# A change to a kernel

A Trainium2 kernel in Tile for eight cores. Each change is traced through the code before it is run; then its result is given, and at the end why.

## The inputs

From the reference program:

~~~python
D_MODEL = 1024
BATCH = 1
SEQ = 512
DEPTH = 1
CHUNK = 64
Q_BLOCK = 128
HEAD_DIM = 64
ROT_DIM = HEAD_DIM // 4
ROPE_THETA = 500000.0
RMS_EPS = 1e-6
A_HEADS = 4
A_QK_DIM = HEAD_DIM
A_V_DIM = 2 * HEAD_DIM
A_WIDTH = A_HEADS * A_V_DIM
B_HEADS = 8
B_QK_DIM = HEAD_DIM
B_LATENT = 128
B_OUT_DIM = HEAD_DIM
B_WIDTH = B_HEADS * B_OUT_DIM
IDX_HEADS = 8
IDX_DIM = 64
IDX_TOPK_MAX = 256
MIX_WIDTH = A_WIDTH + B_WIDTH
IN_SIZES = (A_HEADS * A_QK_DIM, A_HEADS * A_QK_DIM, A_HEADS * A_QK_DIM, A_HEADS * A_QK_DIM,
            A_HEADS * A_V_DIM,
            B_HEADS * B_QK_DIM, B_QK_DIM, B_LATENT, IDX_HEADS * IDX_DIM, IDX_DIM, IDX_HEADS)
N_IN = sum(IN_SIZES)
N_EXPERTS = 32
TOP_K = 4
D_FF = D_MODEL
SWIGLU_LIMIT = 7.0
SWIGLU_ALPHA = 1.702
EXPERT_BLOCK = 256
kernel_name = "hybrid_diffattn_dsa_moe_block"
_drawn_inputs = setup_float32
def setup_float32(seed: int = 0) -> dict:
    key = jax.random.key(0)
    ks = jax.random.split(key, 24)
    def nrm(k, shape, scale):
        return jax.random.normal(k, shape, jnp.float32) * scale
    D = D_MODEL
    return {
        "x": nrm(ks[0], (BATCH, SEQ, D), 1.0),
        "c": nrm(ks[1], (BATCH, D), 1.0),
        "norm1_g": 1.0 + nrm(ks[2], (DEPTH, D), 0.02),
        "norm2_g": 1.0 + nrm(ks[3], (DEPTH, D), 0.02),
        "w_ada": nrm(ks[4], (DEPTH, D, 6 * D), D ** -0.5),
        "b_ada": nrm(ks[5], (DEPTH, 6 * D), 0.02),
        "w_in": nrm(ks[6], (DEPTH, D, N_IN), D ** -0.5),
        "w_out": nrm(ks[7], (DEPTH, MIX_WIDTH, D), MIX_WIDTH ** -0.5),
        "a_q_norm_g": 1.0 + nrm(ks[8], (DEPTH, A_QK_DIM), 0.02),
        "a_k_norm_g": 1.0 + nrm(ks[9], (DEPTH, A_QK_DIM), 0.02),
        "a_lambda": nrm(ks[10], (DEPTH, 4, A_QK_DIM), 0.1),
        "a_sub_g": 1.0 + nrm(ks[11], (DEPTH, A_V_DIM), 0.02),
        "b_q_norm_g": 1.0 + nrm(ks[12], (DEPTH, B_QK_DIM), 0.02),
        "b_k_norm_g": 1.0 + nrm(ks[13], (DEPTH, B_QK_DIM), 0.02),
        "b_kv_norm_g": 1.0 + nrm(ks[14], (DEPTH, B_LATENT), 0.02),
        "b_w_uv": nrm(ks[15], (DEPTH, B_HEADS, B_LATENT, B_OUT_DIM), B_LATENT ** -0.5),
        "router_w": nrm(ks[16], (DEPTH, D, N_EXPERTS), D ** -0.5),
        "router_b": nrm(ks[17], (DEPTH, N_EXPERTS), 0.01),
        "w_gate": nrm(ks[18], (DEPTH, N_EXPERTS, D, D_FF), D ** -0.5),
        "b_gate": nrm(ks[19], (DEPTH, N_EXPERTS, D_FF), 0.01),
        "w_up": nrm(ks[20], (DEPTH, N_EXPERTS, D, D_FF), D ** -0.5),
        "b_up": nrm(ks[21], (DEPTH, N_EXPERTS, D_FF), 0.01),
        "w_down": nrm(ks[22], (DEPTH, N_EXPERTS, D_FF, D), D_FF ** -0.5),
        "b_down": nrm(ks[23], (DEPTH, N_EXPERTS, D), 0.01),
    }
def setup_float32(seed=0):
    import zlib
    import numpy as np
    out = dict(_drawn_inputs(seed))
    spreads = {}
    factors = {'a_q_norm_g': 5.706,
     'a_k_norm_g': 6.586,
     'b_q_norm_g': 8.0,
     'b_k_norm_g': 8.0,
     'b_kv_norm_g': 4.006,
     'router_b': 3.878,
     'b_gate': 28.45,
     'b_up': 35.23,
     'b_down': 31.874,
     'norm2_g': 2.901,
     'a_sub_g': 6.411}
    for name, (base, spread) in spreads.items():
        noise = np.random.default_rng([zlib.crc32(name.encode()), seed]).standard_normal(out[name].shape)
        drawn = base * np.exp(spread * noise) if base else spread * noise
        out[name] = __import__('jax').numpy.asarray(drawn.astype(out[name].dtype))
    for name, factor in factors.items():
        out[name] = (out[name] * factor).astype(out[name].dtype)
    return out
def setup_inputs():
    return {k: jnp.asarray(v).astype(jnp.bfloat16) for k, v in setup_float32(0).items()}
~~~

## The kernel

This version passes the check below. Parts that the changes do not touch are left out, as marked.

~~~python
import math
import numpy as np
import ml_dtypes
import concourse.bass as bass
import concourse.tile as tile
from concourse import mybir
BF = mybir.dt.bfloat16
F16 = mybir.dt.float16
F32 = mybir.dt.float32
I32 = mybir.dt.int32
AF = mybir.ActivationFunctionType
OP = mybir.AluOpType
AX = mybir.AxisListType
GROUPS = [list(range(8))]
EPS = 1e-6
NEG = -1.0e9
def input_shard_spec():
    s8 = ("core_a", "core_b", "hbm")
    return {
        "x": (None, s8, None),
        "w_ada": (None, None, s8),
        "b_ada": (None, s8),
# ... lines 23 to 32 left out
    pos = np.arange(512, dtype=np.float64)
# ... lines 34 to 75 left out
def kernel(tc, ins, outs):
# ... lines 77 to 85 left out
    V, S, T, P, Y = nc.vector, nc.scalar, nc.tensor, nc.gpsimd, nc.sync
    mm = T.matmul
    def bc(ap, n):
        return ap.unsqueeze(2).to_broadcast([ap.shape[0], ap.shape[1], n])
    def bm(ap, n):
        return ap.unsqueeze(1).to_broadcast([ap.shape[0], n, ap.shape[1]])
    def allgather(dst, src, pattern, stream=None):
        with tc.collective(replica_groups=GROUPS, shared_outs=[dst], sems=1, stream=stream) as cc:
            (r,) = cc.sems
            cc.remote_dma_broadcast_einops(dst, src, remote_sem=r, repeat=pattern)
            trig = cc.last_trigger
            cc.wait_inc(r, 16, acquire=[dst])
        return trig
    def alltoall(dst, src, pattern, stream=None):
        with tc.collective(replica_groups=GROUPS, shared_outs=[dst], sems=1, stream=stream) as cc:
            (r,) = cc.sems
            cc.remote_dma_broadcast_einops(dst, src, remote_sem=r, rearrange=pattern)
            cc.wait_inc(r, 16, acquire=[dst])
    ENG = mybir.EngineType
    SYNC = mybir.DependencyInfo(mybir.DependencyClass.Sync, mybir.DependencyReason.DATA)
    def after(load, other):
        tc.add_manual_dep(load.ins, other.ins.name, SYNC, reason="the send goes first")
    RING = 12
    with tc.sbuf_pool(name="cst", bufs=1) as cp, tc.sbuf_pool(name="ring", bufs=RING) as rp, \
            tc.psum_pool(name="ps", bufs=8) as pp, tc.sbuf_pool(name="late", bufs=1) as pl:
        def bank(dt=F32, n=512):
            return pp.tile([128, n], dt, name="bank", tag="bank")
        def view(ps, n):
            return ps[:, 0:64 * n].rearrange("p (c t) -> p c t", t=64)
        def unit():
            return rp.tile([128, 8, 512], BF, name="u", tag="u")
        pid = Y.partition_id()
        pc = cp.tile([128, 314], F32, name="pc")
        mrow = cp.tile([1, 512], BF, name="mrow")
        c16 = cp.tile([128, 256], F16, name="c16")
        cbf = cp.tile([128, 640], BF, name="cbf")
        id16, rot16 = c16[:, 0:128], c16[:, 128:256]
        idb, blkb, upb, repb = cbf[:, 0:128], cbf[:, 128:256], cbf[:, 256:384], (cbf[:, 384:512], cbf[:, 512:640])
        ctab, stab, mcol, sel, idf = pc[:, 0:64], pc[:, 64:128], pc[:, 128:132], pc[:, 132:136], pc[:, 136:264]
        anti, want = pc[0:49, 264:313], pc[0:1, 313:314]
        onesb = cp.tile([128, 128], BF, name="onesb")
        epst = cp.tile([128, 1], F32, name="epst")
        modall = cp.tile([128, 8, 6], F32, name="modall")
        ebias = cp.tile([128, 96], F32, name="ebias")
        x1T = cp.tile([128, 8, 64], F32, name="x1T")
        md = modall[:].rearrange("p r f -> p (r f)")
        hall = cp.tile([128, 8, 8, 64], BF, name="hall")
        gall = cp.tile([32, 8, 64], F32, name="gall")
        h2 = pl.tile([128, 8, 64], F32, name="h2")
        h2h = pl.tile([128, 8, 64], F16, name="h2h")
        h2l = pl.tile([128, 8, 64], F16, name="h2l")
        h2b = pl.tile([128, 8, 64], BF, name="h2b")
        lgs = pl.tile([64, 4, 32], F32, name="lgs")
        v8r = pl.tile([64, 8], F32, name="v8r")
        nm = pl.tile([64, 4], F32, name="nm")
        gown = pl.tile([32, 64], F32, name="gown")
        rows2 = pl.tile([96, 128], BF, name="rows2")
        rotf = cp.tile([128, 128], F32, name="rotf")
        rw = pl.tile([128, 8, 32], BF, name="rw")
        rb = pl.tile([1, 32], BF, name="rb")
        dum = pl.tile([128, 1], F32, name="dum")
        dall = pl.tile([128, 8, 1], F32, name="dall")
        def rsq(dst, src, inv_n, tmp):
            S.activation(tmp, src, AF.Ln, bias=epst[:src.shape[0], :], scale=inv_n)
            S.activation(dst, tmp, AF.Exp, scale=-0.5)
        units = {}
        wgv = ins["w_gate"][0].rearrange("e (k p) n -> e p k n", p=128)
        wuvv = ins["w_up"][0].rearrange("e (k p) n -> e p k n", p=128)
        wdv = ins["w_down"][0].rearrange("e (k p) n -> e p k n", p=128)
        order = []
        def ghalf(e, hf):
            order.append(("g", e, hf))
            order.append(("u", e, hf))
# ... lines 159 to 164 left out
        def load_unit(dep=None):
            kind, e, hf = key = order.pop(0)
            u = unit()
            src = {"g": wgv, "u": wuvv, "d": wdv}[kind]
            i = Y.dma_start(out=u[:], in_=src[e, :, :, 512 * hf:512 * hf + 512])
            if dep is not None:
                after(i, dep)
            units[key] = u
        wrk = {ENG.PE, ENG.Activation, ENG.DVE, ENG.SP}
        with tc.manual_schedule(engines=wrk), tc.sbuf_pool(name="pa", bufs=1) as pa, tc.sbuf_pool(name="pw", bufs=1) as pw:
            xt = pa.tile([64, 1024], BF, name="xt")
            rowc = pa.tile([8, 128], BF, name="rowc")
            rows1 = pa.tile([22, 128], BF, name="rows1")
            rows3 = pa.tile([6, 128], BF, name="rows3")
            wuv = pa.tile([128, 8, 64], BF, name="wuv")
            lamv = pa.tile([128, 256], BF, name="lamv")
            def rowsof(ap, n):
                return ap.rearrange("o (r q) -> (o r) q", q=n)
            S.preload_act_table_set("natural_log_exp_and_others")
# ... lines 184 to 186 left out
            zrow = pa.tile([1, 256], BF, name="zrow")
# ... lines 188 to 192 left out
            def adav(k):
                u = ada[0 if k < 4 else 1][:].rearrange("p a b -> p (a b)")
                return u[:, (k % 4) * 768:(k % 4) * 768 + 768]
            def ldada(g_):
                Y.dma_start(out=ada[g_][:].rearrange("p a b -> p (a b)")[:, 0:3072].rearrange("p (k n) -> p k n", n=768),
                            in_=wav[:, 4 * g_:4 * g_ + 4, :])
# ... lines 199 to 211 left out
            wv_ = ins["w_in"][0].rearrange("(k p) n -> p k n", p=128)
            def ld(dst, lo, hi, dep=None):
                i = Y.dma_start(out=dst, in_=wv_[:, :, lo:hi])
                if dep is not None:
                    after(i, dep)
# ... lines 217 to 219 left out
            Y.dma_start(out=mrow[:], in_=mrd[bass.ds(pid, 1), :])
            def warm(n, dep=None):
                ps = bank()
                for i in range(n):
                    w_ = mm(ps[:], lhsT=idb, rhs=cbf[:, 0:512], start=True, stop=True)
                    if dep is not None and i == 0:
                        after(w_, dep)
            tp = bank(BF)
            T.transpose(tp[:, 0:8], rowc[:], idb[0:8, 0:8])
            csl = pa.tile([128, 8], F32, name="csl")
            sl = pa.tile([128, 8], F32, name="sl")
            sl2 = pa.tile([128, 8], F32, name="sl2")
            shl = pa.tile([128, 8, 2], F16, name="shl")
# ... lines 233 to 242 left out
            xr = pa.tile([64, 1024], F32, name="xr")
            ssx = pa.tile([64, 1], F32, name="ssx")
            rx = pa.tile([64, 4], F32, name="rx")
# ... lines 246 to 259 left out
            cols = cp.tile([128, 28], F32, name="cols")
# ... lines 261 to 264 left out
            mown = pa.tile([128, 6], F32, name="mown")
# ... lines 266 to 282 left out
            gq = pa.tile([128, 4], F32, name="gq")
            V.tensor_scalar(gq[:], cols[:, 22:26], 0.125, None, OP.mult)
            gsub = pa.tile([128, 1], F32, name="gsub")
            V.tensor_scalar(gsub[:], cols[:, 26:27], 0.8, None, OP.mult)
            gkv = cols[:, 27:28]
            idf2 = pa.tile([128, 64], F32, name="idf2")
            V.tensor_tensor(idf2[:], repb[0][:, 0:64], repb[1][:, 0:64], OP.add)
            ikp = pa.tile([128, 2, 64], F16, name="ikp")
            qih = pa.tile([128, 4, 128], F16, name="qih")
            qil = pa.tile([128, 4, 128], F16, name="qil")
            qbd = pa.tile([128, 8, 128], F16, name="qbd")
            qbl = pa.tile([128, 8, 128], F16, name="qbl")
# ... lines 295 to 298 left out
            blkf = pa.tile([128, 128], F32, name="blkf")
            V.tensor_copy(blkf[:], blkb)
            onesf = pa.tile([128, 1], F32, name="onesf")
            V.memset(onesf[:], 1.0)
            ikall = pa.tile([128, 2, 8, 64], F16, name="ikall")
            kall = pa.tile([128, 10, 8, 64], F16, name="kall")
            vall = pa.tile([128, 5, 8, 64], F16, name="vall")
            kp = pa.tile([128, 10, 64], F16, name="kp")
            vp = pa.tile([128, 5, 64], F16, name="vp")
            g1c = pa.tile([128, 8], F32, name="g1c")
            V.scalar_tensor_tensor(g1c[:], md[:, 8:16], 1.0, n1g, OP.add, OP.mult)
            hT = [pa.tile([128, 4, 64], F32, name="hT%d" % i) for i in range(2)]
            hhi = [pa.tile([128, 4, 64], F16, name="hhi%d" % i) for i in range(2)]
            hlo = [pa.tile([128, 4, 64], F16, name="hlo%d" % i) for i in range(2)]
# ... lines 313 to 319 left out
            V.tensor_tensor(hlo[1][:], hT[1][:], hhi[1][:], OP.subtract)
            def proj(dst, w, col, m, hs):
                n = len(hs) * 8
                i = 0
                for h in hs:
                    for k in range(8):
                        mm(dst, lhsT=w[:, k, col:col + m], rhs=h[k // 4][:, k % 4, :], start=(i == 0), stop=(i == n - 1))
                        i += 1
            def ropemm(raw, nch):
                rp_ = bank()
                mm(rp_[:, 0:nch * 64], lhsT=rotf[:], rhs=raw, start=True, stop=True)
                return view(rp_, nch)
            def sbuf(ps, nch, eng=None):
                raw = pw.tile([128, nch, 64], F32, name="raw%d" % nch)
                S.copy(raw[:], view(ps, nch))
                return raw[:]
            def sumsq(ps, nch, ones, dt=F32):
                sq = pw.tile([128, 5 if dt == F32 else 8, 64], dt, name="sq%d" % (dt == F32), tag="sq%d" % (dt == F32))
                S.activation(sq[:, 0:nch], ps, AF.Square)
                ss = bank()
                mm(ss[:, 0:nch * 64], lhsT=ones, rhs=sq[:, 0:nch], start=True, stop=True)
                return view(ss, nch)
            def rstd(ssv, nch, inv_n):
                ln = pw.tile([128, 5, 64], F32, name="ln")
                rs = pw.tile([128, 5, 64], F32, name="rs")
                rsq(rs[:, 0:nch], ssv, inv_n, ln[:, 0:nch])
                return rs
# ... lines 347 to 352 left out
            i1 = pa.tile([128, 64], F32, name="i1")
            i2 = pa.tile([128, 64], F32, name="i2")
# ... lines 355 to 383 left out
            t1 = pw.tile([128, 5, 64], F32, name="t1")
            t2 = pw.tile([128, 5, 64], F32, name="t2")
# ... lines 386 to 392 left out
            wsel = pa.tile([128, 4], F32, name="wsel")
# ... lines 394 to 397 left out
            wdg = pa.tile([128, 4, 64], F32, name="wdg")
# ... lines 399 to 401 left out
            rels = {}
            def halves(ap, h):
                return ap.rearrange("p (r h t) -> p r h t", h=2, t=32)[:, :, h, :]
            def sc_qk(j):
                ps = bank()
                for i, (a, b) in enumerate(((qih, 0), (qih, 1), (qil, 0))):
                    mm(ps[:], lhsT=a[:, j, :], rhs=ikall[:, b], start=(i == 0), stop=(i == 2))
                rels[j] = pw.tile([128, 512], F32, name="rel%d" % j, tag="rel%d" % j)
                S.activation(rels[j][:], ps[:], AF.Relu)
            def sc_w(j):
                for h in range(2):
                    mm(sph[64 * h:64 * h + 64, :], lhsT=wdg[:, j, :], rhs=halves(rels[j][:], h), start=False, stop=(j == 3))
            mm(sph, lhsT=onesb[0:1, :], rhs=halves(mrow[:], 0), start=True, stop=False)
            sqk = pw.tile([128, 512], F32, name="sqk", tag="rel3")[:, 0:320].rearrange("p (c t) -> p c t", t=64)
# ... lines 416 to 424 left out
            kn = pw.tile([128, 5, 64], F32, name="kn")
# ... lines 426 to 432 left out
            t1 = pw.tile([128, 5, 64], F32, name="t1")
            t2 = pw.tile([128, 5, 64], F32, name="t2")
# ... lines 435 to 444 left out
            sc0 = pa.tile([128, 256], F32, name="sc0")
            S.copy(sc0[:], sph)
            ROUNDS = 11
            wka = pa.tile([128, 256], F32, name="wka")
            wkb = pa.tile([128, 256], F32, name="wkb")
            selb = pa.tile([128, 256], BF, name="selb")
            lst = pa.tile([128, 8 * ROUNDS], F32, name="lst")
            lts = pa.tile([49, 128], F32, name="lts")
            mgd = pa.tile([128, 49], F32, name="mgd")
            thr = pa.tile([128, 1], F32, name="thr")
            cnt = pa.tile([128, 1], F32, name="cnt")
            bad = pa.tile([1, 1], I32, name="bad")
            fulla, fullb = xr[:, 0:512], xr[:, 512:1024]
            def topk():
                cur = sph
                for r in range(ROUNDS):
                    v8 = lst[:, 8 * r:8 * r + 8]
                    yield V.max(v8, cur)
                    nxt = wka if r % 2 == 0 else wkb
                    if r < ROUNDS - 1:
                        yield V.match_replace(nxt[:], v8, cur, -3.0e38)
                    cur = nxt[:]
            def topk_end1():
                lt = bank()
                T.transpose(lt[0:49, 0:128], lst[:, 39:88], idf)
                V.tensor_copy(lts[:, 0:64], lt[0:49, 64:128])
                V.tensor_copy(lts[:, 64:128], lt[0:49, 0:64])
            def topk_end1b():
                rv = bank()
                mm(rv[:, 0:49], lhsT=lts[:], rhs=anti, start=True, stop=True)
                V.tensor_tensor(mgd[:], rv[:, 0:49], lst[:, 39:88], OP.min)
                V.tensor_reduce(thr[:], mgd[:], AX.X, OP.max)
                V.tensor_scalar(thr[:], thr[:], 0.5 * NEG, None, OP.max)
                V.tensor_scalar(wka[:], sc0[:], thr[:, 0:1], 0.0, OP.is_ge, OP.add, accum_out=cnt[:])
            def topk_end2():
                tot = bank()
                mm(tot[0:1, 0:1], lhsT=cnt[:], rhs=onesf[:], start=True, stop=True)
                V.tensor_scalar(selb[:], sc0[:], thr[:, 0:1], NEG, OP.is_lt, OP.mult)
                V.tensor_scalar(bad[:], tot[0:1, 0:1], want, None, OP.not_equal)
# ... lines 484 to 503 left out
            def step(n):
                for _ in range(n):
                    i = next(tk, None)
                    if i is not None:
                        last[0] = i
            def qproj(u, cs, ps):
                for c in cs:
                    proj(view(ps, 4)[:, c, :], u, 128 * c, 128, both)
            def qfin1(gi, psq, rs):
                kn = pw.tile([128, 512], F32, name="qkn%d" % (gi // 2), tag="rel%d" % (gi // 2))[:, 0:256].rearrange("p (c t) -> p c t", t=64)
                V.scalar_tensor_tensor(kn, psq, gq[:, gi:gi + 1], rs[:, 0:4], OP.mult, OP.mult)
                t1 = pw.tile([128, 512], F32, name="qt%d" % (gi // 2), tag="rel%d" % (2 + gi // 2))[:, 0:256].rearrange("p (c t) -> p c t", t=64)
                P.tensor_tensor(t1, kn, bm(ctab, 4), OP.mult)
                return t1, ropemm(kn, 4)
            def qfin2(half, t1, rpv):
                t2 = pw.tile([128, 4, 64], F32, name="qu%d" % half, tag="qu")
                V.tensor_tensor(t2[:], rpv, bm(stab, 4), OP.mult)
                P.tensor_tensor(t1, t1, t2[:], OP.add)
                for hf in range(2):
                    pr, cr = slice(64 * hf, 64 * hf + 64), slice(64 * hf, 64 * hf + 64)
                    S.copy(qbd[pr, 4 * half:4 * half + 4, cr], t1[pr])
                    P.tensor_tensor(qbl[pr, 4 * half:4 * half + 4, cr], t1[pr], qbd[pr, 4 * half:4 * half + 4, cr], OP.subtract)
# ... lines 526 to 552 left out
            lp = pa.tile([128, 2, 64], F32, name="lp")
            l2 = pa.tile([128, 2], F32, name="l2")
            neglam = pa.tile([128, 1], F32, name="neglam")
            lv = lamv[:].rearrange("p (a b d) -> p a b d", a=2, b=2)
            wuvs = pa.tile([128, 512], F16, name="wuvs")
# ... lines 558 to 564 left out
            vtok = pa.tile([128, 4, 512], F16, name="vtok")
            vb = pa.tile([128, 4, 512], F16, name="vb")
            g2c = pa.tile([128, 8], F32, name="g2c")
            P.tensor_scalar(g2c[:], md[:, 32:40], 1.0, None, OP.add)
            P.tensor_tensor(g2c[:], g2c[:], n2g, OP.mult)
            lgc = pa.tile([64, 32], F32, name="lgc")
            rc2 = pa.tile([64, 2], F32, name="rc2")
            shf = pa.tile([128, 8], F16, name="shf")
            shr = pa.tile([128, 8], F32, name="shr")
            shb = pa.tile([128, 2, 8, 64], F16, name="shb")
# ... lines 575 to 578 left out
            mx = pa.tile([128, 8], F32, name="mx")
            sm = pa.tile([128, 8], F32, name="sm")
            rc = pa.tile([128, 8], F32, name="rc")
            dg = pa.tile([128, 8, 128], F16, name="dg")
            pj = {}
            def vtokens(kb):
                tp = bank(F16, 512)
                for c in range(4):
                    T.transpose(tp[:, 128 * c:128 * c + 128], vall[:, c, 2 * kb:2 * kb + 2, :], id16)
                S.copy(vtok[:, kb, :], tp[:, 0:512])
            def vlat(kb):
                ps = bank()
                mm(ps[:], lhsT=vall[:, 4, 2 * kb:2 * kb + 2, :], rhs=wuvs[:], start=True, stop=True)
                S.copy(vb[:, kb, :], ps[:])
            def scores(j):
                ps = bank()
                kc = min(j, 4)
                mm(ps[:], lhsT=qbd[:, j, :], rhs=kall[:, kc], start=True, stop=False)
                mm(ps[:], lhsT=qbd[:, j, :], rhs=kall[:, 5 + kc], start=False, stop=False)
                if j < 4:
                    mm(ps[:], lhsT=onesb[0:1, :], rhs=mrow[:], start=False, stop=False)
                mm(ps[:], lhsT=qbl[:, j, :], rhs=kall[:, kc], start=False, stop=(j < 4))
                return ps
            def rowmax(j, ps):
                V.tensor_reduce(mx[:, j:j + 1], ps[:], AX.X, OP.max, negate=True)
            def expo(j, ps):
                p = pw.tile([128, 512], F16, name="p%d" % (j % 4))
                S.activation(p[:], ps[:], AF.Exp, bias=mx[:, j:j + 1], accum_out=sm[:, j:j + 1])
                pj[j] = p
            def diag(j):
                V.reciprocal(rc[:, j:j + 1], sm[:, j:j + 1])
                if 2 <= j < 4:
                    V.tensor_scalar(dg[:, j, :], id16, rc[:, j:j + 1], neglam[:, 0:1], OP.mult, OP.mult)
                else:
                    V.tensor_scalar(dg[:, j, :], id16, rc[:, j:j + 1], None, OP.mult)
            def transmm(js):
                ps = bank()
                for kb in range(4):
                    for i, j in enumerate(js):
                        mm(ps[:, 128 * kb:128 * kb + 128], lhsT=pj[j][:, 128 * kb:128 * kb + 128], rhs=dg[:, j, :],
                           start=(i == 0), stop=(i == len(js) - 1))
                return ps
            def transev(ps, nm_, eng):
                pt = pw.tile([128, 4, 128], F16, name=nm_, tag=nm_)
                dst = pt[:].rearrange("p a b -> p (a b)")
                if eng is S:
                    S.copy(dst, ps[:])
                else:
                    V.tensor_copy(dst, ps[:])
                return pt
            abA = pa.tile([128, 4, 64], F16, name="abA")
            abB = [pa.tile([128, 2, 64], F16, name="abB%d" % i) for i in range(2)]
# ... lines 631 to 668 left out
            for half in range(2):
                mm(mps[half][:, 0:256], lhsT=onesb[0:1, :], rhs=zrow[:], start=True, stop=False)
            def outp(src, ks, sp):
                for half in range(2):
                    for dch in range(4):
                        for i, k in enumerate(ks):
                            mm(view(mps[half], 4)[:, dch, :], lhsT=uo[half][:, k, 128 * dch:128 * dch + 128], rhs=src[:, i, :],
                               start=False, stop=(sp and k == ks[-1] and dch == 3))
# ... lines 677 to 710 left out
            sq = pw.tile([128, 8, 64], BF, name="sqx", tag="sq0")
            ss = bank()
            sc = bank()
            xg = [pw.tile([128, 512], F32, name="xg%d" % i, tag="rel%d" % i)[:, 0:256].rearrange("p (c t) -> p c t", t=64) for i in range(2)]
            mx1 = pw.tile([128, 512], F32, name="mx1", tag="rel2")[:, 0:256].rearrange("p (c t) -> p c t", t=64)
# ... lines 716 to 728 left out
            r2 = pa.tile([128, 2, 64], F32, name="r2")
# ... lines 730 to 763 left out
        with tc.manual_schedule(engines=moe), tc.sbuf_pool(name="pm", bufs=1) as pm:
            while order:
                load_unit(tr_g)
            iot = pm.tile([128, 256], BF, name="iot")
            P.iota(iot[:], pattern=[[1, 256]], base=1, channel_multiplier=0, allow_small_or_imprecise_dtypes=True)
            xe = [pm.tile([128, 8, 256], BF, name="xe%d" % i) for i in range(2)]
            gt = [pm.tile([128, 8, 256], BF, name="gt%d" % i) for i in range(2)]
            ut = pm.tile([128, 8, 256], BF, name="ut")
            th = pm.tile([128, 8, 256], BF, name="th")
            ty = [pm.tile([128, 8, 256], BF, name="ty%d" % i) for i in range(2)]
            y = [pm.tile([128, 2, 1024], BF, name="y%d" % i) for i in range(3)]
            pt = [pm.tile([128, 2, 512], BF, name="ptm%d" % i) for i in range(4)]
            pe = [pm.tile([128, 4, 256], BF, name="pe%d" % i) for i in range(4)]
            pg = pm.tile([128, 4, 256], BF, name="peg")
            p01 = pm.tile([128, 8, 512], BF, name="p01")
# ... lines 779 to 786 left out
            h2t = [pm.tile([128, 4, 512], BF, name="h2t%d" % i) for i in range(2)]
            go = pm.tile([128, 4, 4], F32, name="go")
            mk = pm.tile([128, 4, 4], BF, name="mk")
            cni = pm.tile([1, 4], I32, name="cni")
            pos = pm.tile([128, 4, 4], F32, name="pos")
            gp, cps, pps = bank(), bank(), bank()
            gpv = gp[:, 0:16].rearrange("p (b e) -> p b e", e=4)
            def h2tok(b):
                tpb = bank(BF, 1024)
                for dch in range(8):
                    T.transpose(tpb[:, 128 * dch:128 * dch + 128], hall[:, dch, 2 * b:2 * b + 2, :], idb)
                S.copy(h2t[0][:, b, :], tpb[:, 0:512])
                V.tensor_copy(h2t[1][:, b, :], tpb[:, 512:1024])
# ... lines 800 to 812 left out
            cnt_ = {}
            def load_counts(nm_, eng, kind):
                cnt_[nm_] = nc.values_load_multi_w_load_instructions(cni[0:1, 0:4], engines=[kind], min_val=1, max_val=256)[1]
            def regs(nm_, eng, e, shapes):
                srs = [eng.shape_register(8 * i + e) for i in range(len(shapes))]
                eng.move_shape(srs, [f(cnt_[nm_][e]) for f in shapes])
                for i, r in enumerate(srs):
                    nreg[nm_, 4 * i + e] = r
            def sh_n(n):
                return [(1, n)]
            def sh_half(n):
                return [(1, n), (256, 4)]
            def sh_512(n):
                return [(1, ((n - 1) >> 7) * 511 + 1)]
            def sh_128(n):
                return [(1, ((n - 1) >> 7) * 127 + 1)]
            def regs_t(e):
                regs("t", T, e, (sh_n, sh_512, sh_128))
            def regs_s(e):
                regs("s", S, e, (sh_n, sh_512))
            def regs_v(e):
                regs("v", V, e, (sh_n, sh_half))
            def onehot(e):
                for b in range(4):
                    V.tensor_scalar(pe[e][:, b, :], iot[:], pos[:, b, e:e + 1], None, OP.is_equal)
            onehot(0)
            h2tok(2)
            h2tok(3)
# ... lines 841 to 847 left out
            tp = bank(BF)
            T.transpose(tp[:, 0:96], rows2[:], idb[0:96, 0:96])
            V.tensor_copy(ebias[:], tp[:, 0:96])
            def dyn(ap, nm_, i):
                return ap.shape_from_register(nreg[nm_, i])
            def gather(e):
                x_ = xe[e % 2]
                for dch in range(8):
                    ps = bank()
                    for b in range(4):
                        mm(dyn(ps[:, 0:256], "t", e), lhsT=h2t[dch // 4][:, b, 128 * (dch % 4):128 * (dch % 4) + 128],
                           rhs=dyn(pe[e][:, b, :], "t", e), start=(b == 0), stop=(b == 3))
                    if dch % 2 == 0:
                        S.activation(dyn(x_[:, dch, :], "s", e), dyn(ps[:, 0:256], "s", e), AF.Copy)
                    else:
                        V.tensor_copy(dyn(x_[:, dch, :], "v", e), dyn(ps[:, 0:256], "v", e))
            def scatter_onehot(e):
                for b in range(4):
                    V.tensor_scalar(pg[:, b, :], iot[:], pos[:, b, e:e + 1], go[:, b, e:e + 1], OP.is_equal, OP.mult)
            def scatter_t(e):
                tpp = bank(BF, 1024)
                for b in range(4):
                    T.transpose(tpp[:, 128 * b:128 * b + 128], pg[:, b, 0:128], idb)
                S.copy(pt[e][:, 0, :], tpp[:, 0:512])
                ps = bank()
                for b in range(4):
                    mm(dyn(ps[:, 128 * b:128 * b + 128], "t", 8 + e), lhsT=pg[:, b, 128:256], rhs=dyn(idb, "t", 8 + e), start=True, stop=True)
                S.activation(dyn(pt[e][:, 1, :], "s", 4 + e), dyn(ps[:], "s", 4 + e), AF.Copy)
            def gateup(e, hf):
                x_, a = xe[e % 2], gt[e % 2]
                for f in range(4 * hf, 4 * hf + 4):
                    fo = (f % 4) * 128
                    pg_, pu_ = bank(), bank()
                    for dst, kind in ((pg_, "g"), (pu_, "u")):
                        w = units[kind, e, hf]
                        for k in range(8):
                            mm(dyn(dst[:, 0:256], "t", e), lhsT=w[:, k, fo:fo + 128], rhs=dyn(x_[:, k, :], "t", e), start=(k == 0), stop=(k == 7))
                    gd, ud = dyn(a[:, f, :], "v", e), dyn(ut[:, f, :], "v", e)
                    V.tensor_scalar(gd, dyn(pg_[:, 0:256], "v", e), ebias[:, 8 * e + f:8 * e + f + 1], 7.0, OP.add, OP.min)
                    V.tensor_scalar(ud, dyn(pu_[:, 0:256], "v", e), ebias[:, 32 + 8 * e + f:33 + 8 * e + f], 7.0, OP.add, OP.min)
                    S.activation(dyn(th[:, f, :], "s", e), dyn(a[:, f, :], "s", e), AF.Tanh, scale=0.851)
                ff = slice(4 * hf, 4 * hf + 4)
                uh = dyn(ut[:, ff, :], "v", 4 + e)
                V.tensor_scalar(uh, uh, -7.0, 1.0, OP.max, OP.add)
                c0, c1 = slice(0, 128), slice(128, 256)
                V.tensor_tensor(ut[:, ff, c0], ut[:, ff, c0], a[:, ff, c0], OP.mult)
                V.scalar_tensor_tensor(a[:, ff, c0], th[:, ff, c0], 1.0, ut[:, ff, c0], OP.add, OP.mult)
                P.tensor_tensor(ut[:, ff, c1], ut[:, ff, c1], a[:, ff, c1], OP.mult)
                P.tensor_tensor(th[:, ff, c1], th[:, ff, c1], ut[:, ff, c1], OP.mult)
                P.tensor_tensor(a[:, ff, c1], th[:, ff, c1], ut[:, ff, c1], OP.add)
            def down(e):
                a, t_ = gt[e % 2], ty[e % 2]
                for dch in range(8):
                    w = units["d", e, dch // 4]
                    do = (dch % 4) * 128
                    ps = bank()
                    for f in range(8):
                        mm(dyn(ps[:, 0:256], "t", e), lhsT=w[:, f, do:do + 128], rhs=dyn(a[:, f, :], "t", e), start=(f == 0), stop=(f == 7))
                    bia = ebias[:, 64 + 8 * e + dch:65 + 8 * e + dch]
                    if dch % 2 == 0:
                        V.tensor_scalar(dyn(t_[:, dch, :], "v", e), dyn(ps[:, 0:256], "v", e), 0.5, bia, OP.mult, OP.add)
                    else:
                        S.activation(dyn(t_[:, dch, :], "s", e), dyn(ps[:, 0:256], "s", e), AF.Identity, scale=0.5, bias=bia)
            def totok(e):
                t_ = ty[e % 2]
                tpy = bank(BF, 1024)
                for dch in range(8):
                    T.transpose(tpy[:, 128 * dch:128 * dch + 128], t_[:, dch, 0:128], idb)
                S.copy(y[e % 3][:, 0, 0:512], tpy[:, 0:512])
                V.tensor_copy(y[e % 3][:, 0, 512:1024], tpy[:, 512:1024])
                for q in range(2):
                    ps = bank()
                    for i in range(4):
                        mm(dyn(ps[:, 128 * i:128 * i + 128], "t", 8 + e), lhsT=t_[:, 4 * q + i, 128:256], rhs=dyn(idb, "t", 8 + e), start=True, stop=True)
                    S.activation(dyn(y[e % 3][:, 1, 512 * q:512 * q + 512], "s", 4 + e), dyn(ps[:], "s", 4 + e), AF.Copy)
            def combine(es, dch, extra=None):
                ps = bank()
                n = len(es)
                for i, e in enumerate(es):
                    mm(ps[:], lhsT=y[e % 3][:, 0, 128 * dch:128 * dch + 128], rhs=pt[e][:, 0, :], start=(i == 0), stop=False)
                if extra is not None:
                    mm(ps[:], lhsT=idb, rhs=extra, start=False, stop=False)
                for i, e in enumerate(es):
                    mm(dyn(ps[:], "t", 4 + e), lhsT=y[e % 3][:, 1, 128 * dch:128 * dch + 128], rhs=dyn(pt[e][:, 1, :], "t", 4 + e), start=False, stop=(i == n - 1))
                return ps
            gather(0)
            for t_ in (gt[0], ut):
                V.memset(t_[:, :, 0:128], 0.0)
# ... lines 936 to 939 left out
            for e in range(4):
                gateup(e, 0)
                if e < 3:
                    onehot(e + 1)
# ... lines 944 to 952 left out
            for dch in range(8):
                ps = combine((0, 1, 2), dch)
                if dch % 2 == 0:
                    S.copy(p01[:, dch, :], ps[:])
                else:
                    V.tensor_scalar(p01[:, dch, :], ps[:], md[:, 40 + dch:41 + dch], None, OP.mult)
            down(3)
            totok(3)
            oo = pm.tile([64, 1024], BF, name="oo")
            ov = out[0].rearrange("(r t) f -> t r f", t=64)
            part_, rsv_ = unit(), unit()
            part, rsv = ([u[:].rearrange("p a b -> p (a b)").rearrange("p (h s k t) -> p h s k t", h=2, s=8, k=4)[:, i] for i in range(2)]
                         for u in (part_, rsv_))
            for hf in range(2):
                for d_ in range(4):
                    dch = 4 * hf + d_
                    dst = part[hf][:, :, d_, :]
                    gcol = md[:, 40 + dch:41 + dch]
                    if d_ % 2 == 0:
                        ps = combine((3,), dch, p01[:, dch, :])
                        S.activation(dst, ps[:].rearrange("p (s t) -> p s t", t=64), AF.Copy, scale=gcol)
                    else:
                        ps = combine((3,), dch)
                        V.scalar_tensor_tensor(dst, ps[:].rearrange("p (s t) -> p s t", t=64), gcol,
                                               p01[:, dch, :].rearrange("p (s t) -> p s t", t=64), OP.mult, OP.add)
                alltoall(rsv[hf], part[hf], "R p S k t -> S p R k t", (None, "second")[hf])
            warm(6)
            fin = [bank(), bank()]
            oav, trs = [], []
            for hf in range(2):
                for k in range(4):
                    mm(fin[hf][0:64, 128 * k:128 * k + 128], lhsT=x1T[:, 4 * hf + k, :], rhs=idf, start=(k == 0), stop=False)
            for hf in range(2):
                for k in range(4):
                    for r in range(8):
                        mm(fin[hf][0:64, 128 * k:128 * k + 128], lhsT=rsv[hf][:, r, k, :], rhs=idb, start=False, stop=(k == 3 and r == 7))
                if hf == 0:
                    S.copy(oo[:, 0:512], fin[0][0:64, :])
                else:
                    V.tensor_copy(oo[:, 512:1024], fin[1][0:64, :])
                oall = unit()
                oav.append(oall[0:64].rearrange("p a b -> p (a b)").rearrange("p (r f) -> p r f", r=8))
                trs.append(allgather(oav[hf], oo[:, 512 * hf:512 * hf + 512], "R p f -> S p R f", (None, "second")[hf]))
            after(Y.dma_start(out=ov[:, :, 0:512], in_=oav[0]), trs[1])
            Y.dma_start(out=ov[:, :, 512:1024], in_=oav[1])
~~~

## The check

Each version is built for the chip and then run in the instruction-level simulator with its race detector on. The run must end, and the outputs must be finite and agree with the reference within bounds. A version can fail by a data race, a semaphore race, a deadlock, NaN or inf, wrong values, a read of memory that it has not written, or a refusal by the build. The simulator fills memory that was never written with NaN and refuses most reads of bytes that still belong to an earlier tile. Tile gives a tile its slot at its first write; tiles of one tag take their slots in the order in which the code first writes them, while other ready work may be reordered; a deadlock over slots is found when the kernel is built.

## Change 1, to the kernel above

~~~diff
--- before.py
+++ after.py
@@ -787,7 +787,10 @@
             h2t = [pm.tile([128, 4, 512], BF, name="h2t%d" % i) for i in range(2)]
             go = pm.tile([128, 4, 4], F32, name="go")
             mk = pm.tile([128, 4, 4], BF, name="mk")
-            cni = pm.tile([1, 4], I32, name="cni")
+            cni = pm.tile([1, 5], I32, name="cni")
+            cnm = pm.tile([1, 1], F32, name="cnm")
+            posx = pm.tile([128, 4, 4], F32, name="posx")
+            over = []
             pos = pm.tile([128, 4, 4], F32, name="pos")
             gp, cps, pps = bank(), bank(), bank()
             gpv = gp[:, 0:16].rearrange("p (b e) -> p b e", e=4)
@@ -834,7 +837,7 @@
                 regs("v", V, e, (sh_n, sh_half))
             def onehot(e):
                 for b in range(4):
-                    V.tensor_scalar(pe[e][:, b, :], iot[:], pos[:, b, e:e + 1], None, OP.is_equal)
+                    V.tensor_scalar((pe[0] if over else pe[e])[:, b, :], iot[:], (posx if over else pos)[:, b, e:e + 1], None, OP.is_equal)
             onehot(0)
             h2tok(2)
             h2tok(3)
@@ -849,32 +852,39 @@
             T.transpose(tp[:, 0:96], rows2[:], idb[0:96, 0:96])
             V.tensor_copy(ebias[:], tp[:, 0:96])
             def dyn(ap, nm_, i):
-                return ap.shape_from_register(nreg[nm_, i])
+                return ap if over else ap.shape_from_register(nreg[nm_, i])
+            def par(bufs, e):
+                return bufs[0] if over else bufs[e % 2]
+            def ybuf(e):
+                return y[1] if over else y[e % 3]
+            def place():
+                return posx if over else pos
             def gather(e):
-                x_ = xe[e % 2]
+                x_, pe_ = par(xe, e), pe[0] if over else pe[e]
                 for dch in range(8):
                     ps = bank()
                     for b in range(4):
                         mm(dyn(ps[:, 0:256], "t", e), lhsT=h2t[dch // 4][:, b, 128 * (dch % 4):128 * (dch % 4) + 128],
-                           rhs=dyn(pe[e][:, b, :], "t", e), start=(b == 0), stop=(b == 3))
+                           rhs=dyn(pe_[:, b, :], "t", e), start=(b == 0), stop=(b == 3))
                     if dch % 2 == 0:
                         S.activation(dyn(x_[:, dch, :], "s", e), dyn(ps[:, 0:256], "s", e), AF.Copy)
                     else:
                         V.tensor_copy(dyn(x_[:, dch, :], "v", e), dyn(ps[:, 0:256], "v", e))
             def scatter_onehot(e):
                 for b in range(4):
-                    V.tensor_scalar(pg[:, b, :], iot[:], pos[:, b, e:e + 1], go[:, b, e:e + 1], OP.is_equal, OP.mult)
+                    V.tensor_scalar(pg[:, b, :], iot[:], place()[:, b, e:e + 1], go[:, b, e:e + 1], OP.is_equal, OP.mult)
             def scatter_t(e):
+                pt_ = pt[0] if over else pt[e]
                 tpp = bank(BF, 1024)
                 for b in range(4):
                     T.transpose(tpp[:, 128 * b:128 * b + 128], pg[:, b, 0:128], idb)
-                S.copy(pt[e][:, 0, :], tpp[:, 0:512])
+                S.copy(pt_[:, 0, :], tpp[:, 0:512])
                 ps = bank()
                 for b in range(4):
                     mm(dyn(ps[:, 128 * b:128 * b + 128], "t", 8 + e), lhsT=pg[:, b, 128:256], rhs=dyn(idb, "t", 8 + e), start=True, stop=True)
-                S.activation(dyn(pt[e][:, 1, :], "s", 4 + e), dyn(ps[:], "s", 4 + e), AF.Copy)
+                S.activation(dyn(pt_[:, 1, :], "s", 4 + e), dyn(ps[:], "s", 4 + e), AF.Copy)
             def gateup(e, hf):
-                x_, a = xe[e % 2], gt[e % 2]
+                x_, a = par(xe, e), par(gt, e)
                 for f in range(4 * hf, 4 * hf + 4):
                     fo = (f % 4) * 128
                     pg_, pu_ = bank(), bank()
@@ -892,12 +902,13 @@
                 c0, c1 = slice(0, 128), slice(128, 256)
                 V.tensor_tensor(ut[:, ff, c0], ut[:, ff, c0], a[:, ff, c0], OP.mult)
                 V.scalar_tensor_tensor(a[:, ff, c0], th[:, ff, c0], 1.0, ut[:, ff, c0], OP.add, OP.mult)
-                P.tensor_tensor(ut[:, ff, c1], ut[:, ff, c1], a[:, ff, c1], OP.mult)
-                P.tensor_tensor(th[:, ff, c1], th[:, ff, c1], ut[:, ff, c1], OP.mult)
-                P.tensor_tensor(a[:, ff, c1], th[:, ff, c1], ut[:, ff, c1], OP.add)
-            def down(e):
-                a, t_ = gt[e % 2], ty[e % 2]
-                for dch in range(8):
+                G_ = V if over else P
+                G_.tensor_tensor(ut[:, ff, c1], ut[:, ff, c1], a[:, ff, c1], OP.mult)
+                G_.tensor_tensor(th[:, ff, c1], th[:, ff, c1], ut[:, ff, c1], OP.mult)
+                G_.tensor_tensor(a[:, ff, c1], th[:, ff, c1], ut[:, ff, c1], OP.add)
+            def down(e, chunks=range(8)):
+                a, t_ = par(gt, e), par(ty, e)
+                for dch in chunks:
                     w = units["d", e, dch // 4]
                     do = (dch % 4) * 128
                     ps = bank()
@@ -908,27 +919,30 @@
                         V.tensor_scalar(dyn(t_[:, dch, :], "v", e), dyn(ps[:, 0:256], "v", e), 0.5, bia, OP.mult, OP.add)
                     else:
                         S.activation(dyn(t_[:, dch, :], "s", e), dyn(ps[:, 0:256], "s", e), AF.Identity, scale=0.5, bias=bia)
-            def totok(e):
-                t_ = ty[e % 2]
-                tpy = bank(BF, 1024)
-                for dch in range(8):
-                    T.transpose(tpy[:, 128 * dch:128 * dch + 128], t_[:, dch, 0:128], idb)
-                S.copy(y[e % 3][:, 0, 0:512], tpy[:, 0:512])
-                V.tensor_copy(y[e % 3][:, 0, 512:1024], tpy[:, 512:1024])
-                for q in range(2):
+            def totok(e, hvs=(0, 1)):
+                t_, y_ = par(ty, e), ybuf(e)
+                for q in hvs:
+                    tpy = bank(BF)
+                    for i in range(4):
+                        T.transpose(tpy[:, 128 * i:128 * i + 128], t_[:, 4 * q + i, 0:128], idb)
+                    if q == 0:
+                        S.copy(y_[:, 0, 0:512], tpy[:, 0:512])
+                    else:
+                        V.tensor_copy(y_[:, 0, 512:1024], tpy[:, 0:512])
+                for q in hvs:
                     ps = bank()
                     for i in range(4):
                         mm(dyn(ps[:, 128 * i:128 * i + 128], "t", 8 + e), lhsT=t_[:, 4 * q + i, 128:256], rhs=dyn(idb, "t", 8 + e), start=True, stop=True)
-                    S.activation(dyn(y[e % 3][:, 1, 512 * q:512 * q + 512], "s", 4 + e), dyn(ps[:], "s", 4 + e), AF.Copy)
+                    S.activation(dyn(y_[:, 1, 512 * q:512 * q + 512], "s", 4 + e), dyn(ps[:], "s", 4 + e), AF.Copy)
             def combine(es, dch, extra=None):
                 ps = bank()
                 n = len(es)
                 for i, e in enumerate(es):
-                    mm(ps[:], lhsT=y[e % 3][:, 0, 128 * dch:128 * dch + 128], rhs=pt[e][:, 0, :], start=(i == 0), stop=False)
+                    mm(ps[:], lhsT=ybuf(e)[:, 0, 128 * dch:128 * dch + 128], rhs=(pt[0] if over else pt[e])[:, 0, :], start=(i == 0), stop=False)
                 if extra is not None:
                     mm(ps[:], lhsT=idb, rhs=extra, start=False, stop=False)
                 for i, e in enumerate(es):
-                    mm(dyn(ps[:], "t", 4 + e), lhsT=y[e % 3][:, 1, 128 * dch:128 * dch + 128], rhs=dyn(pt[e][:, 1, :], "t", 4 + e), start=False, stop=(i == n - 1))
+                    mm(dyn(ps[:], "t", 4 + e), lhsT=ybuf(e)[:, 1, 128 * dch:128 * dch + 128], rhs=dyn((pt[0] if over else pt[e])[:, 1, :], "t", 4 + e), start=False, stop=(i == n - 1))
                 return ps
             gather(0)
             for t_ in (gt[0], ut):
@@ -937,6 +951,9 @@
                 regs_t(e)
                 regs_s(e)
                 regs_v(e)
+            V.tensor_reduce(cnm[:], cps[0:1, 0:4], AX.X, OP.max)
+            V.tensor_scalar(cni[:, 4:5], cnm[:], 256.5, None, OP.is_gt)
+            more = nc.values_load(cni[0:1, 4:5], engines=[ENG.PE, ENG.Activation, ENG.DVE, ENG.SP], min_val=0, max_val=1)
             for e in range(4):
                 gateup(e, 0)
                 if e < 3:
@@ -956,17 +973,40 @@
                     S.copy(p01[:, dch, :], ps[:])
                 else:
                     V.tensor_scalar(p01[:, dch, :], ps[:], md[:, 40 + dch:41 + dch], None, OP.mult)
-            down(3)
-            totok(3)
-            oo = pm.tile([64, 1024], BF, name="oo")
-            ov = out[0].rearrange("(r t) f -> t r f", t=64)
+            again = {key: unit() for key in (("g", 0), ("g", 1), ("u", 0), ("u", 1), ("d", 0), ("d", 1))}
+            with tc.If(more > 0):
+                over.append(True)
+                V.tensor_scalar(posx[:], pos[:], -256.0, None, OP.add)
+                for e in range(4):
+                    for (kind, hf), u in again.items():
+                        src = {"g": wgv, "u": wuvv, "d": wdv}[kind]
+                        Y.dma_start(out=u[:], in_=src[e, :, :, 512 * hf:512 * hf + 512])
+                        units[kind, e, hf] = u
+                    onehot(e)
+                    scatter_onehot(e)
+                    gather(e)
+                    scatter_t(e)
+                    gateup(e, 0)
+                    gateup(e, 1)
+                    down(e)
+                    totok(e)
+                    for dch in range(8):
+                        ps = combine((e,), dch)
+                        V.scalar_tensor_tensor(p01[:, dch, :], ps[:], md[:, 40 + dch:41 + dch] if dch % 2 else 1.0, p01[:, dch, :], OP.mult, OP.add)
+                over.clear()
+            oo = pm.tile([128, 2, 256], BF, name="oo")
+            x1p = pm.tile([128, 8, 64], F32, name="x1p")
+            for hf in range(2):
+                for kk in range(2):
+                    P.tensor_copy(x1p[:, 4 * hf + 2 * kk:4 * hf + 2 * kk + 2], x1T[:, 4 * hf + kk:4 * hf + 4:2])
+            ov = out[0].rearrange("(r t) (h q c) -> h q t r c", t=64, h=2, q=2)
             part_, rsv_ = unit(), unit()
             part, rsv = ([u[:].rearrange("p a b -> p (a b)").rearrange("p (h s k t) -> p h s k t", h=2, s=8, k=4)[:, i] for i in range(2)]
                          for u in (part_, rsv_))
-            for hf in range(2):
+            def send(hf):
                 for d_ in range(4):
                     dch = 4 * hf + d_
-                    dst = part[hf][:, :, d_, :]
+                    dst = part[hf][:, :, (0, 2, 1, 3)[d_], :]
                     gcol = md[:, 40 + dch:41 + dch]
                     if d_ % 2 == 0:
                         ps = combine((3,), dch, p01[:, dch, :])
@@ -976,22 +1016,26 @@
                         V.scalar_tensor_tensor(dst, ps[:].rearrange("p (s t) -> p s t", t=64), gcol,
                                                p01[:, dch, :].rearrange("p (s t) -> p s t", t=64), OP.mult, OP.add)
                 alltoall(rsv[hf], part[hf], "R p S k t -> S p R k t", (None, "second")[hf])
-            warm(6)
+            down(3, range(6))
+            totok(3, (0,))
+            down(3, range(6, 8))
+            send(0)
+            totok(3, (1,))
+            send(1)
             fin = [bank(), bank()]
-            oav, trs = [], []
             for hf in range(2):
-                for k in range(4):
-                    mm(fin[hf][0:64, 128 * k:128 * k + 128], lhsT=x1T[:, 4 * hf + k, :], rhs=idf, start=(k == 0), stop=False)
+                for kk in range(2):
+                    mm(fin[hf][:, 128 * kk:128 * kk + 128], lhsT=x1p[:, 4 * hf + 2 * kk:4 * hf + 2 * kk + 2, :], rhs=idf, start=(kk == 0), stop=False)
             for hf in range(2):
-                for k in range(4):
+                for kk in range(2):
                     for r in range(8):
-                        mm(fin[hf][0:64, 128 * k:128 * k + 128], lhsT=rsv[hf][:, r, k, :], rhs=idb, start=False, stop=(k == 3 and r == 7))
+                        mm(fin[hf][:, 128 * kk:128 * kk + 128], lhsT=rsv[hf][:, r, 2 * kk:2 * kk + 2, :], rhs=idb, start=False, stop=(kk == 1 and r == 7))
                 if hf == 0:
-                    S.copy(oo[:, 0:512], fin[0][0:64, :])
+                    S.copy(oo[:, 0], fin[0][:, 0:256])
                 else:
-                    V.tensor_copy(oo[:, 512:1024], fin[1][0:64, :])
+                    V.tensor_copy(oo[:, 1], fin[1][:, 0:256])
                 oall = unit()
-                oav.append(oall[0:64].rearrange("p a b -> p (a b)").rearrange("p (r f) -> p r f", r=8))
-                trs.append(allgather(oav[hf], oo[:, 512 * hf:512 * hf + 512], "R p f -> S p R f", (None, "second")[hf]))
-            after(Y.dma_start(out=ov[:, :, 0:512], in_=oav[0]), trs[1])
-            Y.dma_start(out=ov[:, :, 512:1024], in_=oav[1])
+                oav = oall[:].rearrange("p a b -> p (a b)")[:, 0:2048].rearrange("p (r c) -> p r c", r=8)
+                allgather(oav, oo[:, hf], "R p c -> S p R c", (None, "second")[hf])
+                for q in range(2):
+                    Y.dma_start(out=ov[hf, q], in_=oav[64 * q:64 * q + 64])
~~~

### Trace

1. The diff, hunk by hunk.
- Hunk 1: `cni` grows from [1,4] to [1,5] I32; new `cnm` [1,1] F32, `posx` [128,4,4] F32 and the Python list `over`.
- Hunk 2: `onehot` picks `pe[0]`/`posx` when `over` is non-empty.
- Hunk 3: `dyn`, `par`, `ybuf`, `place`; `gather`, `scatter_onehot`, `scatter_t`, `gateup` take buffers through them.
- Hunk 4: the Pool multiplies go to V when `over`; `down` gets `chunks`.
- Hunk 5: `totok` splits into two [128,512] BF banks, by `hvs`; `combine` uses `ybuf` and `pt`.
- Hunk 6: `cnm` from `cps`, `cni[:, 4:5]`, `more` loaded on PE, ACT, DVE and SP.
- Hunk 7: six `again` units of tag "u"; a runtime `tc.If(more > 0)` overflow pass; `down(3)`/`totok(3)` move behind it; `oo` becomes [128,2,256]; `x1p`; `part` slots permuted.
- Hunk 8: `send` interleaved with `down(3)`; `warm(6)` removed; `fin` on 128 rows; four output DMAs.

2. Hunk 1 and space. `posx` is 64 B per partition, `x1p` 8·64·4 = 2048 B, and `oo` falls from 2048 B to 1024 B. Growth is a little over 1 KiB. The writer of `cni[0:1, 0:4]` is left out (800 to 812), so its shape cannot be judged.

3. `over` is a trace-time switch. Outside the If it is empty, so `dyn` returns the register shape, `par(xe, e)` is `xe[e % 2]` and `ybuf(e)` is `y[e % 3]`, as before. `over.append(True)` runs at trace time inside the If and `over.clear()` at its end, so `down(3, ...)` afterwards gets `gt[1]`, `ty[1]`, `y[0]`, `pt[3]`.

4. Does the overflow pass clobber what expert 3 still needs? Besides `posx` and the `again` units, it writes `pe[0]`, `pg`, `xe[0]`, `gt[0]`, `ut`, `th`, `ty[0]`, `y[1]`, `pt[0]` and `p01`. Afterwards `down(3)` reads `gt[1]` and writes `ty[1]`; `totok(3)` writes `y[0]`; `combine((3,))` reads `pt[3]`. The buffers named here are disjoint apart from `p01`, which is updated on purpose: scale 1.0 on even chunks (`gcol` comes later in `send`) and `md` on odd ones. This closes.

5. Hunk 6. `V.tensor_reduce(cnm[:], cps[0:1, 0:4], AX.X, OP.max)` reads PSUM on V along the free dimension, one PSUM input. Does keeping `cps` alive past `gather(0)` starve the eight banks? `gather` needs eight tiles, each evacuated by S or V in turn, and the slots come from a free pool, so seven remaining slots can recycle. The `is_gt` write gives 0 or 1 in I32 in SBUF. Closed, apart from the unseen writer of `cps`.

6. Is the branch taken? The passing code reads counts with `max_val=256` and a `pe` 256 columns wide, so tokens beyond 256 would have no slot. With 512 tokens, `TOP_K = 4` and 32 experts, the mean is 64 per expert. The version before passes without an overflow pass, so `more` is expected to be 0 and every instruction under `tc.If(more > 0)` to be skipped.

7. Hunk 7, the units. `again` makes six new tiles of tag "u". Their only writer is `Y.dma_start(out=u[:], in_=src[e, :, :, 512 * hf:512 * hf + 512])`, inside the If. The next line is `units[kind, e, hf] = u`, Python that always executes at trace time. By hand:
- e = 0: `units["d",0,0]` = `again["d",0]`, `units["d",0,1]` = `again["d",1]`.
- e = 2: the same two tiles under `("d",2,0)` and `("d",2,1)`.
- e = 3: `units["d",3,0]` = `again["d",0]`, `units["d",3,1]` = `again["d",1]`.
Nothing restores the dictionary; `over.clear()` resets only `over`.

8. Who reads these entries after the If? Gate and up of expert 3 are traced in `for e in range(4): gateup(e, 0)` and the lines after it, before the If, so they hold the original tiles. The removed `down(3)` now stands after the If as `down(3, range(6))` and `down(3, range(6, 8))`. There `w = units["d", e, dch // 4]` with e = 3 gives `again["d",0]` for dch 0 to 3 and `again["d",1]` for dch 4 to 7. The originals that `load_unit` filled are not referenced by it.

9. The first trip at run time with `more` = 0: dch 0, f 0, `mm(dyn(ps[:, 0:256], "t", e), lhsT=w[:, f, do:do + 128], ...)` reads `again["d",0][:, 0, 0:128]`. Its DMA was skipped. The slot comes from the ring of `RING = 12`, already used by 24 expert units and others, so the bytes there are still those of an earlier weight unit. Trip dch 4 does the same with `again["d",1]`; dch 7 is the last. Could another write fill these tiles? `part_`, `rsv_` and `oall` are separate tiles; none writes `again`. Had the branch been taken, trip e = 3 would have left expert 3's own `d` halves there and the values would be right; only the skipped branch exposes it.

10. The rest, briefly. `x1T[:, 4*hf+kk:4*hf+4:2]` is chunks kk and kk+2, [128,2,64] on Pool in SBUF. `part` slots (0,2,1,3) put chunk 2 in slot 1, so `rsv[..., 2*kk:2*kk+2]` is also kk and kk+2. Row 64q+t, column 128kk+f of `fin` then matches `ov[hf, q]` with c = 256. `start=(kk == 0)` clears the bits over the bank and all four quadrants once, and kk = 1 overwrites clear columns, as the Trainium skill's PSUM page states for a first matmul and disjoint columns. The halves of `totok(3, (0,))` need `ty` chunks 0 to 3, which `down(3, range(6))` writes. `send(0)` uses y columns 0 to 511, filled by q = 0. Removing `warm(6)` drops only scratch matmuls.

11. Weighing. The unfilled `again["d",*]` tiles meet the PE on every schedule whenever the branch is skipped, before any output is formed. The simulator refuses most reads of bytes that still belong to an earlier tile, so that refusal is expected to come before a comparison of values. If ownership were credited to the new tile anyway, expert 3 would use another unit's weights and give wrong values. Less certain are the unseen `cni`/`cps` lines. The forecast is a refused read of another tile's data in `down(3)`.

Verdict before the run: it reads memory that it has not written, or goes out of bounds (chance of passing: 6 in 100).

### Result

The version read memory that it had not written, or went out of bounds.

~~~text
concourse.bass_interp.WorkerFailure: Worker process crashed during simulation: 1 (exit code 1), 2 (exit code 1), 3 (exit code 1), 4 (exit code 1), 5 (exit code 1), 6 (exit code 1), 7 (exit code 1), 8 (exit code 1)
Worker 1 raised RuntimeError: Attempt to read data for sbuf tensor u_3255 (id: 221) accessed memory that's potentially conflicting with
- u_1469 (line 116, id: 177)
(The other workers' errors are in this exception's `raised`, and on stderr.)
~~~

## Trying a fix

Steps 7 to 9 found it. Likely `u_3255` is the `again` tile for expert 3's down weights that step 9 names; its skipped write left the slot with `u_1469`. The repair gives `units` its earlier entries back once the overflow arm is traced.

~~~diff
--- before.py
+++ after.py
@@ -975,4 +975,5 @@
                     V.tensor_scalar(p01[:, dch, :], ps[:], md[:, 40 + dch:41 + dch], None, OP.mult)
             again = {key: unit() for key in (("g", 0), ("g", 1), ("u", 0), ("u", 1), ("d", 0), ("d", 1))}
+            kept = dict(units)
             with tc.If(more > 0):
                 over.append(True)
@@ -995,4 +996,5 @@
                         V.scalar_tensor_tensor(p01[:, dch, :], ps[:], md[:, 40 + dch:41 + dch] if dch % 2 else 1.0, p01[:, dch, :], OP.mult, OP.add)
                 over.clear()
+                units.update(kept)
             oo = pm.tile([128, 2, 256], BF, name="oo")
             x1p = pm.tile([128, 8, 64], F32, name="x1p")
~~~

`down(3, ...)` reads again the two down units that `load_unit` filled, whichever way the branch goes. They now keep their slots over the arm: 2; even if the 6 for `again` and the 4 for `part_`, `rsv_` and two `oall` were all held with them, that would make 12, which is `RING`. The risks left are slots handed on through a skipped arm, and a fault in the new tail or unseen lines that this stop hid. The tail's indices agree, so a pass is more likely. Chance of passing: 70 in 100.

The patched version passed the check.

The pass confirms that with the restored entries the refused read is gone. It says nothing of a chip, where the patched version was not run. The patch cures the fault and gives up no part of the change. The forecast's sum of 12 slots guessed that no other "u" tile is live there, which rests on left-out lines. No message prints `more`, so the overflow arm's arithmetic is not proven by the pass.

## Why change 1 failed

The rule comes from how the kernel is traced: Python runs the body of `with tc.If(more > 0):` once, whatever `more` later holds, while the DMAs in it run only if the branch is taken. A table of tiles rebound there stays rebound after the join. Before the change, the printed lines hold no runtime arm between `load_unit`, whose DMAs are unconditional, and `down(3)`. By the code, a chip skipping the arm would multiply by the bytes an earlier unit left in the slot, so it would be harmed too (not run).

The trace in hindsight. Steps 7 to 9 hold and decided it. The result settles step 11's choice between a refused read and wrong values. Step 6's "`more` is expected to be 0" was an inference from a mean of 512·4/32 = 64 and from the earlier version's passing without an overflow pass; the refusal fits it, though no message prints `more`. Step 8's "the lines after it" for expert 3's remaining gate and up half rested on left-out lines, as did what step 5 left open about the writer of `cps`. Step 5's "seven remaining slots can recycle" counts only `cps` as held, while other live banks depend on left-out lines. The patched version met no refusal there in the simulator.

To carry over. When a change traces an arm of `tc.If` that rebinds a Python table of tiles, check each lookup of that table after the join: the rebinding happens even when the arm's loads are skipped.
